# PEER gate construction: number format and buffers of the one-hot spread matmuls, home of the transposed gate weights, and how many expert tiles are woven between the batches

A Trainium2 kernel in raw Bass, reviewed for correctness before it was run.

## The reference

~~~python
import jax
import jax.numpy as jnp
from jax import lax
import numpy as np
D_MODEL = 1024
BATCH = 1
SEQ = 256
DEPTH = 2
HGRN_HEADS = 4
HGRN_DIM = 128
HGRN_WIDTH = HGRN_HEADS * HGRN_DIM
RET_HEADS = 4
RET_DIM = 128
RET_WIDTH = RET_HEADS * RET_DIM
SWA_Q_HEADS = 8
SWA_KV_HEADS = 2
SWA_DIM = 64
SWA_Q_WIDTH = SWA_Q_HEADS * SWA_DIM
SWA_KV_WIDTH = SWA_KV_HEADS * SWA_DIM
WINDOW = 128
SWA_BLOCK = 128
N_BRANCHES = 3
CHUNK = 64
ROPE_THETA = 10000.0
N_MEM = 256
X_HEADS = 4
X_DIM = D_MODEL // X_HEADS
PEER_HEADS = 8
PEER_N_KEYS = 128
PEER_N_EXPERTS = PEER_N_KEYS * PEER_N_KEYS
PEER_TOPK = 16
PEER_QDIM = 256
PEER_HALF = PEER_QDIM // 2
PEER_TOK_BLOCK = 128
EPS = 1e-6
NEG_BIG = -1e30
TINY = 1e-30
IN_SIZES = (HGRN_WIDTH,) * 4 + (RET_WIDTH,) * 4 + (SWA_Q_WIDTH, SWA_KV_WIDTH, SWA_KV_WIDTH, N_BRANCHES * D_MODEL)
IN_COLS = int(sum(IN_SIZES))
IN_SPLITS = tuple(int(c) for c in np.cumsum(IN_SIZES)[:-1])
kernel_name = 'hybrid_hgrn2_retnet_swa_peer'
def rmsnorm(x, g):
    xf = x.astype(jnp.float32)
    y = xf * lax.rsqrt(jnp.mean(xf * xf, axis=-1, keepdims=True) + EPS)
    if g is not None:
        y = y * g.astype(jnp.float32)
    return y.astype(x.dtype)
def rope(a, pos, inv_freq):
    ang = pos.astype(jnp.float32)[:, :, None, None] * inv_freq
    cos, sin = jnp.cos(ang), jnp.sin(ang)
    a1, a2 = jnp.split(a.astype(jnp.float32), 2, axis=-1)
    return jnp.concatenate([a1 * cos - a2 * sin, a2 * cos + a1 * sin], axis=-1).astype(a.dtype)
def split_heads(a, n):
    return a.reshape(a.shape[0], a.shape[1], n, -1)
def bhtd(a):
    return jnp.swapaxes(a, 1, 2)
def to_chunks(a):
    b, h, t, d = a.shape
    return jnp.moveaxis(a.reshape(b, h, t // CHUNK, CHUNK, d), 2, 0)
def from_chunks(a):
    n, b, h, c, d = a.shape
    return jnp.moveaxis(a, 0, 2).reshape(b, h, n * c, d)
def hgrn2_chunkwise(q, k, v, log_f):
    f32 = jnp.float32
    b, h, t, dk = q.shape
    dv = v.shape[-1]
    causal = jnp.tril(jnp.ones((CHUNK, CHUNK), dtype=bool))[:, :, None]
    def step(state, inp):
        qc, kc, vc, gc = inp
        cum = jnp.cumsum(gc, axis=2)
        o_inter = jnp.einsum('bhtk,bhkv->bhtv', qc * jnp.exp(cum), state)
        rel = jnp.where(causal, cum[:, :, :, None, :] - cum[:, :, None, :, :], NEG_BIG)
        scores = jnp.einsum('bhtk,bhsk,bhtsk->bhts', qc, kc, jnp.exp(rel))
        o = o_inter + jnp.einsum('bhts,bhsv->bhtv', scores, vc)
        last = cum[:, :, -1:, :]
        state = jnp.exp(last[:, :, 0, :, None]) * state + jnp.einsum('bhsk,bhsv->bhkv', kc * jnp.exp(last - cum), vc)
        return state, o
    s0 = jnp.zeros((b, h, dk, dv), f32)
    xs = tuple(to_chunks(a.astype(f32)) for a in (q, k, v, log_f))
    _, o = lax.scan(step, s0, xs)
    return from_chunks(o).astype(q.dtype)
def retention_chunkwise(q, k, v, log_gamma):
    f32 = jnp.float32
    b, h, t, dk = q.shape
    dv = v.shape[-1]
    idx = jnp.arange(CHUNK, dtype=f32)
    rel = idx[:, None] - idx[None, :]
    decay = jnp.exp(jnp.where(rel >= 0, log_gamma[:, None, None] * rel, NEG_BIG))
    q_decay = jnp.exp(log_gamma[:, None] * (idx + 1.0))[:, :, None]
    k_decay = jnp.exp(log_gamma[:, None] * (CHUNK - 1.0 - idx))[:, :, None]
    c_decay = jnp.exp(log_gamma * CHUNK)[:, None, None]
    def step(state, inp):
        qc, kc, vc = inp
        o_inter = jnp.einsum('bhtk,bhkv->bhtv', qc, state) * q_decay
        scores = jnp.einsum('bhtk,bhsk->bhts', qc, kc) * decay
        o = o_inter + jnp.einsum('bhts,bhsv->bhtv', scores, vc)
        state = c_decay * state + jnp.einsum('bhsk,bhsv->bhkv', kc * k_decay, vc)
        return state, o
    s0 = jnp.zeros((b, h, dk, dv), f32)
    xs = tuple(to_chunks(a.astype(f32)) for a in (q, k, v))
    _, o = lax.scan(step, s0, xs)
    return from_chunks(o).astype(q.dtype)
def swa_sink_attention(q, k, v, sinks):
    f32 = jnp.float32
    b, hq, t, dh = q.shape
    hkv = k.shape[1]
    g = hq // hkv
    nb = t // SWA_BLOCK
    qb = q.reshape(b, hkv, g, nb, SWA_BLOCK, dh)
    def band(a):
        ab = a.reshape(b, hkv, nb, SWA_BLOCK, dh)
        prev = jnp.pad(ab, ((0, 0), (0, 0), (1, 0), (0, 0), (0, 0)))[:, :, :-1]
        return jnp.concatenate([prev, ab], axis=3)
    kw, vw = band(k), band(v)
    s = jnp.einsum('bhgnqd,bhnkd->bhgnqk', qb, kw).astype(f32) * (dh ** -0.5)
    qi = jnp.arange(SWA_BLOCK)[:, None] + SWA_BLOCK
    ki = jnp.arange(2 * SWA_BLOCK)[None, :]
    rel = qi - ki
    in_window = (rel >= 0) & (rel < WINDOW)
    has_prev = (jnp.arange(nb) > 0)[:, None, None] | (ki >= SWA_BLOCK)[None]
    s = jnp.where(in_window[None] & has_prev, s, NEG_BIG)
    sink = sinks.astype(f32).reshape(1, hkv, g, 1, 1, 1)
    m = jnp.maximum(jnp.max(s, axis=-1, keepdims=True), sink)
    p = jnp.exp(s - m)
    denom = jnp.sum(p, axis=-1, keepdims=True) + jnp.exp(sink - m)
    o = jnp.einsum('bhgnqk,bhnkd->bhgnqd', p / denom, vw.astype(f32))
    return o.reshape(b, hq, t, dh).astype(q.dtype)
def memory_cross_attention(h, m, wq, wk, wv, wo):
    b, t, d = h.shape
    nm = m.shape[1]
    q = (h @ wq).reshape(b, t, X_HEADS, X_DIM)
    k = (m @ wk).reshape(b, nm, X_HEADS, X_DIM)
    v = (m @ wv).reshape(b, nm, X_HEADS, X_DIM)
    s = jnp.einsum('bthd,bmhd->bhtm', q, k).astype(jnp.float32) * (X_DIM ** -0.5)
    p = jax.nn.softmax(s, axis=-1)
    o = jnp.einsum('bhtm,bmhd->bthd', p, v.astype(jnp.float32)).reshape(b, t, d).astype(h.dtype)
    return o @ wo
def peer_ffn(h, wq, sub_keys, u_tab, v_tab):
    f32 = jnp.float32
    b, t, d = h.shape
    q = (h @ wq).reshape(b, t, PEER_HEADS, 2, PEER_HALF)
    s = jnp.einsum('bthpd,phnd->bthpn', q, sub_keys).astype(f32)
    sv, si = lax.top_k(s, PEER_TOPK)
    cand = (sv[..., 0, :, None] + sv[..., 1, None, :]).reshape(b, t, PEER_HEADS, PEER_TOPK * PEER_TOPK)
    cv, ci = lax.top_k(cand, PEER_TOPK)
    e1 = jnp.take_along_axis(si[..., 0, :], ci // PEER_TOPK, axis=-1)
    e2 = jnp.take_along_axis(si[..., 1, :], ci % PEER_TOPK, axis=-1)
    n_blk = (b * t) // PEER_TOK_BLOCK
    n_sel = PEER_HEADS * PEER_TOPK
    idx = (e1 * PEER_N_KEYS + e2).reshape(n_blk, PEER_TOK_BLOCK, n_sel)
    gate = jax.nn.softmax(cv, axis=-1).reshape(n_blk, PEER_TOK_BLOCK, n_sel)
    hb = h.reshape(n_blk, PEER_TOK_BLOCK, d)
    def block(args):
        hh, ii, gg = args
        act = jax.nn.gelu(jnp.einsum('td,ted->te', hh, u_tab[ii]).astype(f32), approximate=False)
        return jnp.einsum('te,ted->td', gg * act, v_tab[ii].astype(f32)).astype(hh.dtype)
    return lax.map(block, (hb, idx, gate)).reshape(b, t, d)
def setup_inputs(seed: int = 0) -> dict:
    key = jax.random.key(seed)
    ks = jax.random.split(key, 24)
    f32 = jnp.float32
    nrm = lambda k, shape, scale: jax.random.normal(k, shape, f32) * scale
    gain = lambda k, shape: 1.0 + 0.02 * jax.random.normal(k, shape, f32)
    offset = jax.random.randint(ks[2], (BATCH, 1), 0, 4096, dtype=jnp.int32)
    positions = offset + jnp.arange(SEQ, dtype=jnp.int32)[None, :]
    return {
        'x': nrm(ks[0], (BATCH, SEQ, D_MODEL), 1.0),
        'mem': nrm(ks[1], (BATCH, N_MEM, D_MODEL), 1.0),
        'positions': positions,
        'ln_mix': gain(ks[3], (DEPTH, D_MODEL)),
        'w_in': nrm(ks[4], (DEPTH, D_MODEL, IN_COLS), D_MODEL ** -0.5),
        'lb_param': nrm(ks[5], (DEPTH, HGRN_WIDTH), 1.0),
        'hgrn_norm': gain(ks[6], (DEPTH, HGRN_WIDTH)),
        'swa_sinks': nrm(ks[7], (DEPTH, SWA_Q_HEADS), 0.5),
        'w_br_hgrn': nrm(ks[8], (DEPTH, HGRN_WIDTH, D_MODEL), HGRN_WIDTH ** -0.5),
        'w_br_ret': nrm(ks[9], (DEPTH, RET_WIDTH, D_MODEL), RET_WIDTH ** -0.5),
        'w_br_swa': nrm(ks[10], (DEPTH, SWA_Q_WIDTH, D_MODEL), SWA_Q_WIDTH ** -0.5),
        'w_out': nrm(ks[11], (DEPTH, D_MODEL, D_MODEL), D_MODEL ** -0.5),
        'ln_xq': gain(ks[12], (DEPTH, D_MODEL)),
        'ln_xkv': gain(ks[13], (DEPTH, D_MODEL)),
        'w_xq': nrm(ks[14], (DEPTH, D_MODEL, D_MODEL), D_MODEL ** -0.5),
        'w_xk': nrm(ks[15], (DEPTH, D_MODEL, D_MODEL), D_MODEL ** -0.5),
        'w_xv': nrm(ks[16], (DEPTH, D_MODEL, D_MODEL), D_MODEL ** -0.5),
        'w_xo': nrm(ks[17], (DEPTH, D_MODEL, D_MODEL), D_MODEL ** -0.5),
        'ln_ffn': gain(ks[18], (DEPTH, D_MODEL)),
        'peer_wq': nrm(ks[19], (DEPTH, D_MODEL, PEER_HEADS * PEER_QDIM), D_MODEL ** -0.5),
        'peer_keys': nrm(ks[20], (DEPTH, 2, PEER_HEADS, PEER_N_KEYS, PEER_HALF), PEER_HALF ** -0.5),
        'peer_u': nrm(ks[21], (DEPTH, PEER_N_EXPERTS, D_MODEL), D_MODEL ** -0.5),
        'peer_v': nrm(ks[22], (DEPTH, PEER_N_EXPERTS, D_MODEL), PEER_HEADS ** -0.5),
        'ln_final': gain(ks[23], (D_MODEL,)),
    }
def reference(x, mem, positions, ln_mix, w_in, lb_param, hgrn_norm, swa_sinks, w_br_hgrn, w_br_ret, w_br_swa, w_out, ln_xq, ln_xkv, w_xq, w_xk, w_xv, w_xo, ln_ffn, peer_wq, peer_keys, peer_u, peer_v, ln_final):
    f32 = jnp.float32
    b, t, d = x.shape
    swa_inv_freq = ROPE_THETA ** (-jnp.arange(0, SWA_DIM, 2, dtype=f32) / SWA_DIM)
    ret_inv_freq = ROPE_THETA ** (-jnp.linspace(0.0, 1.0, RET_DIM // 2, dtype=f32))
    log_gamma = jnp.log(1.0 - 2.0 ** (-5.0 - jnp.arange(RET_HEADS, dtype=f32)))
    lb_sm = jax.nn.softmax(lb_param.astype(f32), axis=0)
    lower = jnp.cumsum(lb_sm, axis=0) - lb_sm[0]
    for l in range(DEPTH):
        h = rmsnorm(x, ln_mix[l])
        (hq, hf, hi, hg, rq, rk, rv, rg, sq, sk, sv, gate_logits) = jnp.split(h @ w_in[l], IN_SPLITS, axis=-1)
        lb = lower[l]
        z = hf.astype(f32)
        f_gate = lb + (1.0 - lb) * jax.nn.sigmoid(z)
        log_f = jnp.log(jnp.maximum(f_gate, TINY))
        k_in = (1.0 - lb) * jax.nn.sigmoid(-z)
        qa = bhtd(split_heads(jax.nn.silu(hq), HGRN_HEADS)) * (HGRN_DIM ** -0.5)
        oa = hgrn2_chunkwise(qa, bhtd(split_heads(k_in, HGRN_HEADS)), bhtd(split_heads(hi, HGRN_HEADS)), bhtd(split_heads(log_f, HGRN_HEADS)))
        oa = rmsnorm(bhtd(oa).reshape(b, t, HGRN_WIDTH), hgrn_norm[l]) * jax.nn.silu(hg)
        y_a = oa @ w_br_hgrn[l]
        qb = bhtd(rope(split_heads(rq, RET_HEADS), positions, ret_inv_freq))
        kb = bhtd(rope(split_heads(rk, RET_HEADS), positions, ret_inv_freq)) * (RET_DIM ** -0.5)
        ob = retention_chunkwise(qb, kb, bhtd(split_heads(rv, RET_HEADS)), log_gamma)
        ob = rmsnorm(bhtd(ob), None).reshape(b, t, RET_WIDTH) * jax.nn.silu(rg)
        y_b = ob @ w_br_ret[l]
        qc = bhtd(rope(split_heads(sq, SWA_Q_HEADS), positions, swa_inv_freq))
        kc = bhtd(rope(split_heads(sk, SWA_KV_HEADS), positions, swa_inv_freq))
        oc = swa_sink_attention(qc, kc, bhtd(split_heads(sv, SWA_KV_HEADS)), swa_sinks[l])
        y_c = bhtd(oc).reshape(b, t, SWA_Q_WIDTH) @ w_br_swa[l]
        gates = jax.nn.sigmoid(gate_logits.reshape(b, t, N_BRANCHES, d))
        mixed = gates[:, :, 0] * y_a + gates[:, :, 1] * y_b + gates[:, :, 2] * y_c
        x = x + mixed @ w_out[l]
        x = x + memory_cross_attention(rmsnorm(x, ln_xq[l]), rmsnorm(mem, ln_xkv[l]), w_xq[l], w_xk[l], w_xv[l], w_xo[l])
        x = x + peer_ffn(rmsnorm(x, ln_ffn[l]), peer_wq[l], peer_keys[l], peer_u[l], peer_v[l])
    return rmsnorm(x, ln_final)
_drawn_inputs = setup_inputs
def setup_inputs(seed=0):
    import zlib
    import numpy as np
    out = dict(_drawn_inputs(seed))
    spreads = {}
    factors = {'swa_sinks': 4.165, 'ln_xq': 3.651, 'ln_xkv': 3.042, 'ln_final': 2.904}
    for name, (base, spread) in spreads.items():
        noise = np.random.default_rng([zlib.crc32(name.encode()), seed]).standard_normal(out[name].shape)
        drawn = base * np.exp(spread * noise) if base else spread * noise
        out[name] = jnp.asarray(drawn.astype(out[name].dtype))
    for name, factor in factors.items():
        out[name] = (out[name] * factor).astype(out[name].dtype)
    return out
~~~

## The kernel before

This version passed the check below.

Parts that the change does not touch are left out, as marked.

~~~python
from contextlib import ExitStack
import numpy as np
import concourse.bass as bass
from concourse import mybir
ALU = mybir.AluOpType
ACT = mybir.ActivationFunctionType
AX = mybir.AxisListType
F32 = mybir.dt.float32
F32R = mybir.dt.float32r
BF16 = mybir.dt.bfloat16
I32 = mybir.dt.int32
U32 = mybir.dt.uint32
P = 128
D = 1024
KC = D // P
T = 256
NT = T // P
DEPTH = 2
EPS = 1e-6
TINY = 1e-30
NEG_BIG = -1e30
HEADS = 4
SWA_DIM = 64
N_MEM = 256
XH = 4
PH = 8
TOPK = 16
NK = 128
SLOTS = 4
AHEAD = 96
BATCH = 4
CHUNK = 16
CHUNKS = T // CHUNK
BATCHES = T // BATCH
GB = 8
PURE = 9
MIXED = 2
ALONE = PURE * SLOTS + 2
WOVEN = 24
TURN = 2 * AHEAD - NK
G_RQ, G_RK, G_RV, G_RG, G_SQ, G_SKV, G_HF, G_HQ, G_HI, G_HG = range(10)
G_GATE = 10
G_BR0, G_LATE, G_BR1, G_BR2 = 15, 16, 17, 18
G_BR = (G_BR0, G_BR1, G_BR2)
G_OUT, G_XK, G_XQ, G_XV, G_XO = 19, 21, 23, 25, 27
G_WQ = 29
G_AHEAD = 33
G_MAIN = G_AHEAD + AHEAD // SLOTS
N_MAIN = (NK - AHEAD) // 2
G_TAIL = G_MAIN + N_MAIN
N_TAIL = AHEAD // SLOTS
GROUPS = G_TAIL + N_TAIL
T_RQ, T_RV, T_RG, T_SQ, T_SKV, T_HF, T_HQ, T_HI, T_HG, T_GATE = 0, 8, 12, 16, 20, 24, 28, 32, 36, 40
T_LATE = 64
T_BR = (60, 68, 72)
T_OUT, T_XK, T_XQ, T_XV, T_XO, T_WQ, TILES = 76, 84, 92, 100, 108, 116, 132
P_RV, P_SV, P_HI, P_XV, PAIRS = 0, 2, 3, 5, 9
SQUARES = KC + KC + KC // 2
GATES_OF = (0, KC, 2 * KC)
LEVELS = (0, 1, 2, 4, 8, 16, 32, 64, 128)
CHAIN = 146
def lay_constants():
# ... lines 63 to 67 left out
    freq = np.stack([np.tile(ret, 2), np.tile(swa, 4)], 1)
# ... lines 69 to 95 left out
def build(nc, a):
    ctx = ExitStack()
    with ctx:
        def sb(name, shape, dt=F32):
            return ctx.enter_context(nc.sbuf_tensor(name, shape, dt))
        sems = {}
        def sem(name):
            if name not in sems:
                sems[name] = ctx.enter_context(nc.semaphore(name))
# ... lines 105 to 110 left out
        with nc.sbuf_tensor("o_r", [P, 6144], F32R) as o_r:
            pass
        o_f = sb("o_f", [P, 6144])
        freq = sb("freq", [P, 2])
        ident = sb("ident", [P, P])
        iota = sb("iota", [P, P], BF16)
        iota_f = sb("iota_f", [P, P])
        ones = sb("ones", [P, P])
        zeros = sb("zeros", [P, P], BF16)
        smalls = sb("smalls", [P, DEPTH, 44])
        small = sb("small", [P, 44])
        gains = {"mix": 0, "xq": 8, "xkv": 16, "ffn": 24}
        hgain = small[:, 32:36]
        sink = small[:, 36:44]
        lower_all = sb("lower_all", [P, DEPTH, HEADS])
        low = sb("low", [P, HEADS])
        oml = sb("oml", [P, HEADS])
        gfin = sb("gfin", [P, KC])
        eps_pair = sb("eps", [P, 2])
        eps, spare = eps_pair[:, 0:1], eps_pair[:, 1:2]
        rinv = sb("rinv", [P, T])
        minv = sb("minv", [P, N_MEM])
        negm = sb("negm", [P, 8])
        mx = sb("mx", [P, 8])
        rsum = sb("rsum", [P, 8])
        esink = sb("esink", [P, 8])
        with nc.sbuf_tensor("arena_r", [P, 27392], F32R) as arena_r:
            pass
        arena = sb("arena", [P, 27392])
        def part(at, *shape, dt=F32, of=arena):
            n = int(np.prod(shape)) // (2 if dt is BF16 else 1)
            v = of[:, at:at + n]
            if of is arena and dt is not F32:
                v = v.bitcast(dt)
            if len(shape) == 1:
                return v
            names = "abcd"[:len(shape)]
            return v.rearrange(f"p ({' '.join(names)}) -> p {' '.join(names)}",
                               **{k: n for k, n in zip(names, shape)})
        rq = part(0, HEADS, T)
        rk = part(1024, HEADS, T)
        rtmp = part(2048, HEADS, T)
        st = part(3072, HEADS, 3 * P)
        rv = part(4608, NT, 512)
        rg = part(5632, HEADS, T)
        rgs = part(6656, HEADS, T)
        hf = part(7680, HEADS, T)
        hq = part(8704, HEADS, T)
        hi = part(9728, NT, 512)
# ... lines 160 to 192 left out
        mem = part(24832, KC, N_MEM)
        kT = part(11776, KC, N_MEM)
        xv = part(18688, NT, D)
        keys = part(20736, 2 * PH, NK)
        actv = part(0, AHEAD, T)
        kscore = part(10240, 2, NT, SLOTS, NK)
        pq = part(14336, 2 * SLOTS, T)
        cand = part(16640, PH, TOPK * TOPK)
        candw = part(18688, PH, TOPK * TOPK)
        hot = part(20736, P, TOPK, dt=BF16)
        cidx = part(21760, PH, TOPK, dt=U32)
        cij = part(21888, 2, P, dt=U32)
        cijb = part(22144, 2, P, dt=BF16)
        cbest = part(22272, NT, PH, TOPK)
        gsum = part(22528, NT, PH)
        work = part(22784, NT, SLOTS, NK)
        best = part(23808, NT, PH, 2, TOPK)
        idx = part(24320, NT, PH, 2, TOPK, dt=U32)
        idxb = part(24832, NT, PH, 2, TOPK, dt=BF16)
        sel = part(22784, NT, 3, P)
        col2 = part(26624, T)
        w_head_r = part(26880, T, of=arena_r)
        one1 = part(5120, 2, BATCH, P, of=o_r)
        one2 = part(24576, 2, BATCH, 2, P, of=arena_r)
        stage = part(1024, 2, NK, CHUNK, of=o_f)
        gate_tiles = part(1024, 2, CHUNKS, GB, CHUNK, of=o_f)
        y_rows = part(0, NT, D)
        product = part(24576, T)
        lbp = part(P, DEPTH, HEADS)
        branch_r = [part(0, 3, HEADS, T, of=o_r), part(3072, 3, HEADS, T, of=o_r)]
        mn_r = [part(0, KC, N_MEM, of=o_r), part(2048, KC, N_MEM, of=o_r)]
        xo_r = mn_r
        hr = [h_r[:, 0], h_r[:, 1]]
        gated_r = [part(0, 2, T, of=o_r), part(512, 2, T, of=o_r)]
        bank = ctx.enter_context(nc.psum_tensor("banks", [P, 8, 512], F32))
        four = bank[:, 0:4, :]
        w_pair = bank[:, 2, :].rearrange("p (u t) -> p u t", u=2)
        mixed_2 = part(1024, 2, T)
        mixed = [mixed_2 if s == 2 else bank[:, s, :].rearrange("p (c t) -> p c t", c=2) for s in range(SLOTS)]
        def pview(b, banks, pattern, **k):
            return bank[:, b:b + banks, :].rearrange("p b n -> p (b n)").rearrange(pattern, **k)
        def tile_out(n):
            return bank[:, 4 + n % 2, 0:T]
        def batches_of(q):
            n = BATCHES // MIXED
            return range(min(n, q * n // (WOVEN - 2)), min(n, (q + 1) * n // (WOVEN - 2)))
        def bc(ap, axis, n):
            s = list(ap.shape)
            s.insert(axis, n)
            return ap.unsqueeze(axis).to_broadcast(s)
        def loaded(eng, g, s):
            eng.wait_ge(sem(f"slot{s}_loaded"), (g + 1) * 16)
        def used(eng, g, s):
            eng.wait_ge(sem(f"slot{s}_used"), g + 2)
        block = ctx.enter_context(nc.Block())
        @block.sync
        def _(sp):
            sp.dma_start(lbp, a["lb"]).then_inc(sem("lb_loaded"), 16)
            for k in range(0, KC, 2):
                sp.dma_start(x[:, k:k + 2, :], a["x"][:, k:k + 2, :]).then_inc(sem(f"x{k}_loaded"), 16)
            for dst, src in ((smalls[:, :, :], a["small"]), (freq[:, :], a["c_freq"]), (ident[:, :], a["c_ident"]),
                             (iota_f[:, :], a["c_iota"]), (gfin[:, :], a["gfin"])):
                sp.dma_start(dst, src).then_inc(sem("consts"), 16)
            def load(g, s):
                sp.dma_start(ring[:, s, :], a["stream"][bass.ds(g * SLOTS + s, 1)].rearrange("a p n -> (a p) n")
                             ).then_inc(sem(f"slot{s}_loaded"), 16)
            for s in range(SLOTS):
# ... lines 260 to 263 left out
            with sp.Fori(0, DEPTH) as l:
                def gate_tile(j, parity):
                    sp.wait_ge(sem("multiplied"), l * NK + j * GB - GB)
                    sp.dma_start(gate_tiles[:, parity], a["gates"][:, :, bass.ds(j * GB, GB), :].rearrange("c p b t -> p c b t")
                                 ).then_inc(sem(f"gate{parity}_loaded"), 16)
                def refills(g, slots=range(SLOTS)):
                    for s in slots:
                        refill(l * GROUPS + g, s)
                with sp.Fori(1, G_MAIN + 1) as g:
                    refills(g)
                for parity in range(2):
                    sp.wait_ge(sem(f"gates_kept{parity}"), l * 128 + 144)
                sp.dma_start(gate_tiles[:, 0], a["gates"][:, :, 0:GB, :].rearrange("c p b t -> p c b t")
                             ).then_inc(sem("gate0_loaded"), 16)
# ... lines 278 to 308 left out
        N_CONST = 5 * 16
        @block.gpsimd
        def _(pool):
            def low_part(g, s):
                pool.wait_ge(sem(f"high{s}"), g + 1)
                pool.tensor_tensor(w_lo[:, s, :], ring[:, s, :], w_hi[:, s, :], ALU.subtract
                                   ).then_inc(sem(f"low{s}"), 1)
            low_part(0, 0)
# ... lines 317 to 324 left out
        def _(pe):
            pe.wait_ge(sem("setup_dve"), 1)
            pe.sem_inc(sem("spread"), 2)
            for s in range(SLOTS):
                pe.sem_inc(sem(f"slot{s}_used"), 1)
            def rms_sums(src, chunks, ready, at, out):
                pe.wait_ge(ready, at)
                for k in range(chunks):
                    m = pe.matmul(out, ones[:, :], src[:, k, :], start=(k == 0), stop=(k == chunks - 1))
                return m
            def rms_pairs(at, b=6):
                for k in range(KC):
                    if k % 2 == 0:
                        pe.wait_ge(sem("squared"), at + k // 2 + 1)
                    m = pe.matmul(bank[:, b, 0:T], ones[:, :], square[:, k, :], start=(k == 0), stop=(k == KC - 1))
                m.then_inc(sem("summed"), 1)
            rms_pairs(0)
            pe.wait_ge(sem("consts"), N_CONST)
            with pe.Fori(0, DEPTH) as l:
# ... lines 344 to 560 left out
                def square_sum(k):
                    pe.wait_ge(sem("squared"), l * SQUARES + KC // 2 + KC + k + 1)
                    return pe.matmul(bank[:, 6, 0:T], ones[:, :],
                                     square[:, k, :] if isinstance(k, int) else
                                     square[:, bass.ds(k, 1), :].rearrange("p a t -> p (a t)"),
                                     start=False, stop=True, skip_group_check=True)
                pe.matmul(bank[:, 6, 0:T], zeros[:, :], bc(zeros[:, :], 1, 2), start=True, stop=True)
                with pe.Fori(0, 2) as i:
                    for s in range(SLOTS):
# ... lines 570 to 574 left out
                def key_scores(i, r):
                    pe.wait_ge(sem("bank_free"), l * TILES + T_WQ + (i * 2 + r + 1) * SLOTS + 2)
                    pe.wait_ge(sem("keys_out"), l * 4 + i * 2 + r + 1)
                    for t in range(NT):
                        for k in range(SLOTS):
                            m = pe.matmul(bank[:, 2 * r + t, k * P:(k + 1) * P],
                                          pq[:, r * SLOTS + k, t * P:(t + 1) * P],
                                          keys[:, bass.ds((i * 2 + r) * SLOTS + k, 1), :].rearrange("p a n -> p (a n)"),
                                          start=True, stop=True)
                    m.then_inc(sem("keys_scored"), 1)
                ev("keys_loaded", 16, 16)
                settle()
                with pe.Fori(0, 2) as i:
# ... lines 588 to 593 left out
                    key_scores(i, 1)
                def up(g, s, b, parity):
                    wait_tile(g, s)
                    pe.wait_ge(sem("up_free"), l * NK + b + 1)
                    for k in range(KC):
                        m = product3(tile_out(parity), weights(s, k), [v[:, k, :] for v in hr], k == 0, k == KC - 1)
                    m.then_inc(sem(f"slot{s}_used"), 1)
                def up_group(i):
                    for s in range(SLOTS):
                        up(G_AHEAD + i, s, i * SLOTS + s, s)
                settle()
                with pe.Fori(0, PURE) as i:
                    up_group(i)
                def selection_turn(t):
                    ev("selected", t + 1, NT)
                    for n in range(3):
                        m = pe.transpose(bank[:, t, n * P:(n + 1) * P], sel[:, t, n, :], ident[:, :])
                    m.then_inc(sem("sel_turned"), 1)
                ev("keys_out", 6, 4)
                for t in range(NT):
                    selection_turn(t)
                    up(G_AHEAD + PURE, t, PURE * SLOTS + t, t)
                def spread(j, parity):
                    pe.wait_ge(sem("hot_ready"), l * BATCHES + j + 1)
                    pe.wait_ge(sem("spread_free"), l * BATCHES + j + 1)
                    for t in range(BATCH):
                        for u in range(2):
                            m = pe.matmul(bank[:, 6 + parity, t * P:(t + 1) * P], one1[:, parity, t, :],
                                          one2[:, parity, t, u, :], start=(u == 0), stop=(u == 1))
                    m.then_inc(sem("spread"), 1)
                settle()
                with pe.Fori(0, MIXED) as i:
                    for q in range(WOVEN):
                        for j in batches_of(q):
                            spread(i * (BATCHES // MIXED) + j, j % 2)
                        up(G_AHEAD + PURE + (q + 2) // SLOTS + i * (WOVEN // SLOTS), (q + 2) % SLOTS,
                           ALONE + q + i * WOVEN, q)
                ev("sel_turned_out", 2, 2)
                for b in range(4):
                    pe.matmul(bank[:, b, :], zeros[:, :], bc(zeros[:, :], 1, 4), start=True, stop=True)
                for q in range(ALONE + MIXED * WOVEN, AHEAD):
                    up(G_AHEAD + q // SLOTS, q % SLOTS, q, q)
                def down(g, s, n, parity):
                    wait_tile(g, s)
                    pe.wait_ge(sem("gated"), l * NK + n + 1)
                    for t in range(NT):
                        for u, v in ((0, 0), (1, 0), (0, 1)):
                            for half in range(2):
                                m = pe.matmul(bank[:, 2 * t + half, :], gated_r[v][:, parity, t * P:(t + 1) * P],
                                              (w_hi, w_lo)[u][:, s, half * 512:(half + 1) * 512],
                                              start=False, stop=True, skip_group_check=True)
                        m.then_inc(sem(f"slot{s}_used") if t else sem("down_half"), 1)
                settle()
# ... lines 647 to 665 left out
        def _(act):
            def high_part(g, s):
                loaded(act, g, s)
                act.activation(w_hi[:, s, :], ring[:, s, :], ACT.Copy).then_inc(sem(f"high{s}"), 1)
            act.wait_ge(sem("lb_shifted"), 1)
            act.activation(lbp, lower_all[:, :, :], ACT.Exp).then_inc(sem("lb_exp"), 1)
# ... lines 672 to 679 left out
            act.sem_inc(sem("spread_free"), 2)
            for parity in range(2):
                act.sem_inc(sem(f"gates_kept{parity}"), 16)
            def take_root(n, b=6):
                act.wait_ge(sem("summed"), n + 1)
# ... lines 685 to 688 left out
            with act.Fori(0, DEPTH) as l:
# ... lines 690 to 693 left out
                def split_next(g, s):
                    used(act, l * GROUPS + g, s)
                    high_part(l * GROUPS + g + 1, s)
                def parts(src, dst, made, at, per, done):
                    ev(made, at, per)
                    act.activation(dst, src, ACT.Copy).then_inc(sem(done), 1)
                def high_parts(n):
                    for k in range(KC):
# ... lines 702 to 711 left out
                def evac(g, s, dst):
                    used(act, l * GROUPS + g, s)
                    act.activation(dst, tile_out(s).rearrange("p (a t) -> p a t", a=dst.shape[1]), ACT.Copy
                                   ).then_inc(sem("bank_free"), 1)
                    high_part(l * GROUPS + g + 1, s)
# ... lines 717 to 725 left out
                def by_feature(dst):
                    return lambda n: dst[:, bass.ds(n, 1), :]
                def evac_pair(g, s, pair, dst, cols=2 * P):
                    ev("token_half", pair + 1, PAIRS)
                    act.activation(dst(0), tile_out(0)[:, 0:cols], ACT.Copy).then_inc(sem("bank_free"), 1)
                    used(act, l * GROUPS + g, s)
                    act.activation(dst(1), tile_out(1)[:, 0:cols], ACT.Copy).then_inc(sem("bank_free"), 1)
                    act.sem_inc(sem(f"slot{s + 1}_used"), 1)
                    high_part(l * GROUPS + g + 1, s)
                    high_part(l * GROUPS + g + 1, s + 1)
                def evac_tokens(g, pair, dst, n0=0):
                    for s in (0, 2):
                        evac_pair(g, s, pair + s // 2,
                                  lambda t: dst[:, t, bass.ds((n0 + s) * P, 2 * P)])
                evac_groups(G_RQ, 2, by_feature(part(0, 8, T)))
                ev("angles", 4, 4)
# ... lines 742 to 770 left out
                def window_turned(half):
                    ev("win_turned", half + 1, 2)
                    act.activation(wpt, bank[:, 0:4, 0:3 * P], ACT.Copy).then_inc(sem("win_turned_out"), 1)
                def window_out(half):
                    ev("win_summed", half + 1, 2)
# ... lines 776 to 823 left out
                def scores_across():
                    ev("level_scored", 9, 9)
                    act.activation(st[:, :, P:2 * P], bank[:, 2, :].rearrange("p (h t) -> p h t", h=HEADS), ACT.Copy
                                   ).then_inc(sem("cross_out"), 1)
                def gates_on(g0, n):
# ... lines 829 to 869 left out
                for k in range(KC):
# ... lines 871 to 873 left out
                    if k == 5:
                        evac(G_XK + 1, 0, by_feature(kT)(4))
                act.dma_start(keys, a["keys"][bass.ds(l, 1)].rearrange("a p g n -> (a p) g n")
                              ).then_inc(sem("keys_loaded"), 16)
                for s in range(1, SLOTS):
# ... lines 879 to 887 left out
                for hd in range(XH):
                    ev("x_turned", hd + 1, XH)
                    act.activation(xpt[:, hd], bank[:, hd, :].rearrange("p (c t) -> p c t", c=2), ACT.Copy
                                   ).then_inc(sem("x_turned_out"), 1)
                for b in range(4):
# ... lines 893 to 899 left out
                with act.Fori(0, 2) as i:
                    def scores_out(r):
                        act.wait_ge(sem("keys_scored"), l * 4 + i * 2 + r + 1)
                        act.wait_ge(sem("keys_read"), l * 4 + i * 2 + r + 1)
                        act.activation(kscore[:, r], bank[:, 2 * r:2 * r + 2, :].rearrange("p t (k n) -> p t k n", k=SLOTS),
                                       ACT.Copy).then_inc(sem("keys_out"), 1)
                    evac_group(G_WQ + i * 2, by_feature(pq))
                    for k in range(SLOTS):
                        evac(G_WQ + i * 2 + 1, k, by_feature(pq)(SLOTS + k))
                        if k == 1:
                            scores_out(0)
                    scores_out(1)
                def gelu(g, s, parity, slot):
                    used(act, l * GROUPS + g, s)
                    act.activation(actv[:, slot, :] if isinstance(slot, int) else
                                   actv[:, bass.ds(slot, 1), :].rearrange("p a t -> p (a t)"),
                                   tile_out(parity), ACT.Gelu).then_inc(sem("up_free"), 1)
                    high_part(l * GROUPS + g + 1, s)
                def gelu_group(i):
                    for s in range(SLOTS):
                        gelu(G_AHEAD + i, s, s, i * SLOTS + s)
                with act.Fori(0, PURE - 1) as i:
                    gelu_group(i)
                ev("cand_max", NT, NT)
                act.activation(cbest, cbest, ACT.Exp).then_inc(sem("cand_exp"), 1)
                gelu_group(PURE - 1)
                for t in range(NT):
                    ev("sel_turned", t + 1, 2)
                    act.activation(w_head_r[:, t * P:(t + 1) * P], bank[:, t, 2 * P:3 * P], ACT.Copy)
                    act.activation(col2[:, t * P:(t + 1) * P], bank[:, t, P:2 * P], ACT.Copy
                                   ).then_inc(sem("sel_turned_out"), 1)
                    gelu(G_AHEAD + PURE, t, t, PURE * SLOTS + t)
                ev("keys_read", 6, 4)
                def spread_out(j, parity, chunk, at):
                    act.wait_ge(sem("spread"), l * BATCHES + j + 3)
                    act.activation(chunk[:, :, at:at + BATCH],
                                   bank[:, 6 + parity, :].rearrange("p (t b) -> p b t", t=BATCH), ACT.Copy
                                   ).then_inc(sem("spread_free"), 1)
                per_chunk = CHUNK // BATCH
                with act.Fori(0, MIXED) as i:
                    for q in range(WOVEN):
                        for j in batches_of(q):
                            kept = sem(f"gates_kept{j // per_chunk % 2}")
                            chunk = stage[:, j // per_chunk % 2]
                            if j % per_chunk == 0:
                                act.wait_ge(kept, l * 128 + i * 64 + j // per_chunk // 2 * 16 + 16)
                            spread_out(i * (BATCHES // MIXED) + j, j % 2, chunk, j % per_chunk * BATCH)
                            if j % per_chunk == per_chunk - 1:
                                act.wait_ge(sem("spread_free"), l * BATCHES + i * (BATCHES // MIXED) + j + 3)
                                act.dma_start(a["gates"][bass.ds(i * (CHUNKS // MIXED) + j // per_chunk, 1)].rearrange(
                                    "c p b t -> (c p) b t"), chunk).then_inc(kept, 16)
                        gelu(G_AHEAD + PURE + (q + 2) // SLOTS + i * (WOVEN // SLOTS), (q + 2) % SLOTS, q,
                             ALONE + q + i * WOVEN)
                for q in range(ALONE + MIXED * WOVEN, AHEAD):
                    gelu(G_AHEAD + q // SLOTS, q % SLOTS, q, q)
                def gated_high(m, parity):
                    act.wait_ge(sem("multiplied"), l * NK + m + 1)
                    act.activation(gated_r[0][:, parity, :], product, ACT.Copy
                                   ).then_inc(sem("gated_high"), 1)
                gated_high(0, 0)
# ... lines 960 to 970 left out
                with act.Fori(0, N_TAIL - 1) as i:
                    tail(i, False)
                tail(N_TAIL - 1, True)
                act.activation(spare[:, :], eps[:, :], ACT.Sqrt)
                def y_out(t, half):
                    act.activation(y_rows[:, t, half * 512:(half + 1) * 512], bank[:, 2 * t + half, :], ACT.Copy
                                   ).then_inc(sem(f"y_out{t}{half}"), 1)
                ev("down_half", NK, NK)
# ... lines 979 to 990 left out
        def _(dve):
            chained = [0]
            def link(ins):
                chained[0] += 1
                ins.then_inc(sem("setup_chain"), 1)
                dve.wait_ge(sem("setup_chain"), chained[0])
            dve.memset(eps[:, :], EPS)
# ... lines 998 to 1004 left out
            for d in range(DEPTH):
                link(dve.tensor_tensor(lower_all[:, d, :], lbp[:, d, :], top, ALU.subtract))
            dve.sem_inc(sem("lb_shifted"), 1)
            dve.wait_ge(sem("lb_exp"), 1)
# ... lines 1009 to 1017 left out
            for d in range(DEPTH):
                link(dve.tensor_tensor(lower_all[:, d, :], lower_all[:, d, :], lbp[:, 0, :], ALU.subtract))
            dve.wait_ge(sem("consts"), N_CONST)
            link(dve.tensor_copy(iota[:, :], iota_f[:, :]))
            def scaled(n, gain, done, then=None):
                dve.wait_ge(sem("rooted"), n + 1)
# ... lines 1024 to 1032 left out
            with dve.Fori(0, DEPTH) as l:
                chained = [0]
                def link(ins):
                    chained[0] += 1
                    ins.then_inc(sem("chain"), 1)
                    dve.wait_ge(sem("chain"), l * CHAIN + chained[0])
                def ev(name, n=1, per=1):
# ... lines 1040 to 1042 left out
                def out_of_banks(n):
                    dve.wait_ge(sem("bank_free"), l * TILES + n + 2)
                def low_of(dst, src, hi, high, at, per, done):
                    ev(high, at, per)
                    dve.tensor_tensor(dst, src, hi, ALU.subtract).then_inc(sem(done), 1)
                def normalised(n, gain):
                    def low(k):
                        low_of(hr[1][:, k, :], h[:, k, :], hr[0][:, k, :], "h_high", n * KC + k + 1, 3 * KC, "h_ready")
                    scaled(l * 3 + n, gain, "h_made", low)
                link(dve.tensor_copy(small[:, :], smalls[:, bass.ds(l, 1), :].rearrange("p a n -> p (a n)")))
                link(dve.tensor_copy(low[:, :], lower_all[:, bass.ds(l, 1), :].rearrange("p a n -> p (a n)")))
                link(dve.tensor_scalar(oml[:, :], low[:, :], -1.0, 1.0, ALU.mult, ALU.add))
# ... lines 1055 to 1146 left out
                def span_of(m):
                    c = halves(cum, m)
                    dve.tensor_tensor(halves(span, m)[:, :, 0, :], bc(c[:, :, 0, m - 1], 2, m), c[:, :, 0, :],
                                      ALU.subtract).then_inc(sem("span_ready"), 1)
                def take_level(i):
                    ev("level_scored", i + 1, 9)
# ... lines 1153 to 1205 left out
                for hd in range(HEADS):
                    ins = dve.tensor_scalar(hgs[:, hd, :], hgs[:, hd, :], hgain[:, hd:hd + 1], None, ALU.mult)
                link(ins)
                ev("hgrn_squared")
                summed = pview(6, 2, "p (h t) -> p h t", h=HEADS)
# ... lines 1211 to 1215 left out
                link(dve.reciprocal(rinv[:, :], rinv[:, :]))
                dve.tensor_tensor(hgo, summed, bc(rinv[:, :], 1, HEADS), ALU.mult).then_inc(sem("hgrn_out"), 1)
                gate_branch(1, (0,))
                low_of(branch_r[1][:, 2, :, :], hgo, branch_r[0][:, 2, :, :], "branch_high", 4, 4, "branch_low")
# ... lines 1220 to 1230 left out
                def add_tiles(g0, n0):
                    with dve.Fori(0, 2) as i:
                        for s in range(SLOTS):
                            used(dve, l * GROUPS + g0 + i, s)
                            o = x[:, bass.ds(i * SLOTS + s, 1), :].rearrange("p a t -> p (a t)")
                            dve.tensor_tensor(o, o, tile_out(s), ALU.add).then_inc(sem("bank_free"), 1)
                    out_of_banks(n0 + 2 * SLOTS)
# ... lines 1238 to 1242 left out
                link(dve.reciprocal(rsum[:, :], rsum[:, :]))
                dve.tensor_tensor(xp, xp, bc(rsum[:, :], 2, N_MEM), ALU.mult).then_inc(sem("x_probs"), 1)
                xs = four.rearrange("p b (c m) -> p (b c) m", c=2)
                for b in range(4):
# ... lines 1247 to 1274 left out
                for t in range(NT):
                    link(dve.tensor_copy(idxb[:, t], idx[:, t]))
                    link(dve.tensor_tensor(cand.rearrange("p h (i j) -> p h i j", i=TOPK),
                                           bc(best[:, t, :, 0, :], 3, TOPK), bc(best[:, t, :, 1, :], 2, TOPK), ALU.add))
                    top16([(cbest[:, t, hd], cidx[:, hd], cand[:, hd], candw[:, hd]) for hd in range(PH)])
                    link(dve.tensor_copy(gsum[:, t], cbest[:, t, :, 0]))
                    dve.tensor_tensor(cbest[:, t], cbest[:, t], bc(gsum[:, t], 2, TOPK), ALU.subtract
                                      ).then_inc(sem("cand_max"), 1)
                    cflat = cidx.rearrange("p h k -> p (h k)")
                    dve.tensor_single_scalar(cij[:, 0, :], cflat, 4, ALU.logical_shift_right)
                    link(dve.tensor_single_scalar(cij[:, 1, :], cflat, 15, ALU.bitwise_and))
                    link(dve.tensor_copy(cijb, cij))
                    for side in range(2):
                        link(dve.tensor_tensor(hot, bc(cijb[:, side, :], 2, TOPK), bc(iota[:, 0:TOPK], 1, P), ALU.is_equal))
                        hot4 = hot.rearrange("p (h k) i -> p h k i", h=PH)
                        link(dve.tensor_tensor(hot4, hot4, bc(idxb[:, t, :, side, :], 2, TOPK), ALU.mult))
                        link(dve.tensor_reduce(sel[:, t, side, :], hot, AX.X, ALU.add))
                        if t == NT - 1:
                            if side == 0:
                                ev("cand_exp")
                                link(dve.tensor_reduce(gsum, cbest, AX.X, ALU.add))
                                link(dve.reciprocal(gsum, gsum))
                            dve.tensor_tensor(sel[:, side, 2, :].rearrange("p (h k) -> p h k", h=PH), cbest[:, side],
                                              bc(gsum[:, side], 2, TOPK), ALU.mult).then_inc(sem("selected"), 1)
                def one_hots(i, j, parity):
                    dve.wait_ge(sem("spread"), l * BATCHES + i * (BATCHES // MIXED) + j + 1)
                    dve.tensor_tensor(one1[:, parity], bc(iota_f[:, :], 1, BATCH),
                                      bc(bank[:, bass.ds(i, 1), j * BATCH:(j + 1) * BATCH].rearrange("p a t -> p (a t)"), 2, P),
                                      ALU.is_equal)
                    for t in range(BATCH):
                        at = bass.ds(i * P + j * BATCH + t, 1)
                        ins = dve.scalar_tensor_tensor(one2[:, parity, t], bc(iota_f[:, :], 1, 2), col2[:, at],
                                                       w_pair[:, :, at].to_broadcast([P, 2, P]), ALU.is_equal, ALU.mult)
                    ins.then_inc(sem("hot_ready"), 1)
                def low_part(g, s):
                    dve.wait_ge(sem(f"high{s}"), l * GROUPS + g + 1)
                    dve.tensor_tensor(w_lo[:, s, :], ring[:, s, :], w_hi[:, s, :], ALU.subtract
                                      ).then_inc(sem(f"low{s}"), 1)
                settle()
                with dve.Fori(0, MIXED) as i:
                    dve.wait_ge(sem("sel_turned_out"), l * NT + i + 1)
                    at = bass.ds(i * P, P)
                    dve.tensor_tensor(w_pair[:, 1, at], bank[:, bass.ds(i, 1), 2 * P:3 * P].rearrange("p a t -> p (a t)"),
                                      w_head_r[:, at], ALU.subtract)
                    dve.tensor_copy(w_pair[:, 0, at], w_head_r[:, at]).then_inc(sem("weights_split"), 1)
                    dve.wait_ge(sem("weights_split"), l * MIXED + i + 1)
                    for q in range(WOVEN):
                        for j in batches_of(q):
                            one_hots(i, j, j % 2)
                def multiply(m, slot, parity, b):
                    a3 = actv[:, slot, :] if isinstance(slot, int) else \
                        actv[:, bass.ds(slot, 1), :].rearrange("p a t -> p (a t)")
                    if not (isinstance(m, int) and m == 0):
                        dve.wait_ge(sem("gated"), l * NK + m)
                    dve.tensor_tensor(product.rearrange("p (c t) -> p c t", c=CHUNKS),
                                      a3.rearrange("p (c t) -> p c t", c=CHUNKS), gate_tiles[:, parity, :, b, :], ALU.mult
                                      ).then_inc(sem("multiplied"), 1)
                def gated_low(m, parity):
                    dve.wait_ge(sem("gated_high"), l * NK + m + 1)
                    dve.tensor_tensor(gated_r[1][:, parity, :], product, gated_r[0][:, parity, :],
                                      ALU.subtract).then_inc(sem("gated"), 1)
                settle()
                low_part(G_MAIN, 0)
                low_part(G_MAIN, 1)
                dve.wait_ge(sem("up_free"), l * NK + AHEAD + 2)
                ev("gate0_loaded", 16, 128)
                multiply(0, TURN, 0, 0)
# ... lines 1342 to 1352 left out
                with dve.Fori(0, N_MAIN // 8 - 1) as i:
                    main(i, False)
                main(N_MAIN // 8 - 1, True)
                settle()
                low_part(G_TAIL, 2)
# ... lines 1358 to 1372 left out
                with dve.Fori(0, N_TAIL // 4 - 1) as i:
                    tail(i, False)
                tail(N_TAIL // 4 - 1, True)
                for s in range(SLOTS):
                    used(dve, l * GROUPS + GROUPS - 1, s)
# ... lines 1378 to 1386 left out
def kernel(x, mem, positions, ln_mix, w_in, lb_param, hgrn_norm, swa_sinks, w_br_hgrn, w_br_ret, w_br_swa, w_out,
# ... lines 1388 to 1441 left out
    aps = {n: nc.dram_tensor(f"in_{n}", v.shape, mybir.dt.from_np(v.dtype), kind="ExternalInput").ap()
           for n, v in arrays.items()}
    aps["gates"] = nc.dram_tensor("gates_dram", (CHUNKS, P, NK, CHUNK), F32, kind="Internal").ap()
    aps["out"] = nc.dram_tensor("out_dram", (P, KC, T), F32, kind="ExternalOutput").ap()
# ... lines 1446 to 1450 left out
~~~

## The change

The gate matrix for each token comes from a product of two one-hot matrices, one carrying the gate weights. The edit keeps those one-hots in plain fp32, so a token needs one matmul instead of two over a head/tail split of its weight. ScalarE copies the transposed weights into two spare PSUM banks, one per token block, for VectorE to read directly. The split and its semaphore disappear, and each of the two woven loops now carries 20 up-projection tiles.

~~~diff
--- before.py
+++ after.py
@@ -35,9 +35,9 @@
 GB = 8
 PURE = 9
 MIXED = 2
 ALONE = PURE * SLOTS + 2
-WOVEN = 24
+WOVEN = 20
 TURN = 2 * AHEAD - NK
 G_RQ, G_RK, G_RV, G_RG, G_SQ, G_SKV, G_HF, G_HQ, G_HI, G_HG = range(10)
 G_GATE = 10
 G_BR0, G_LATE, G_BR1, G_BR2 = 15, 16, 17, 18
@@ -133,10 +133,8 @@
         negm = sb("negm", [P, 8])
         mx = sb("mx", [P, 8])
         rsum = sb("rsum", [P, 8])
         esink = sb("esink", [P, 8])
-        with nc.sbuf_tensor("arena_r", [P, 27392], F32R) as arena_r:
-            pass
         arena = sb("arena", [P, 27392])
         def part(at, *shape, dt=F32, of=arena):
             n = int(np.prod(shape)) // (2 if dt is BF16 else 1)
             v = of[:, at:at + n]
@@ -210,11 +208,10 @@
         idx = part(24320, NT, PH, 2, TOPK, dt=U32)
         idxb = part(24832, NT, PH, 2, TOPK, dt=BF16)
         sel = part(22784, NT, 3, P)
         col2 = part(26624, T)
-        w_head_r = part(26880, T, of=arena_r)
-        one1 = part(5120, 2, BATCH, P, of=o_r)
-        one2 = part(24576, 2, BATCH, 2, P, of=arena_r)
+        one1 = part(24576, 2, BATCH, P)
+        one2 = part(25600, 2, BATCH, P)
         stage = part(1024, 2, NK, CHUNK, of=o_f)
         gate_tiles = part(1024, 2, CHUNKS, GB, CHUNK, of=o_f)
         y_rows = part(0, NT, D)
         product = part(24576, T)
@@ -225,9 +222,9 @@
         hr = [h_r[:, 0], h_r[:, 1]]
         gated_r = [part(0, 2, T, of=o_r), part(512, 2, T, of=o_r)]
         bank = ctx.enter_context(nc.psum_tensor("banks", [P, 8, 512], F32))
         four = bank[:, 0:4, :]
-        w_pair = bank[:, 2, :].rearrange("p (u t) -> p u t", u=2)
+        w_sel = bank[:, 2:4, 0:P]
         mixed_2 = part(1024, 2, T)
         mixed = [mixed_2 if s == 2 else bank[:, s, :].rearrange("p (c t) -> p c t", c=2) for s in range(SLOTS)]
         def pview(b, banks, pattern, **k):
             return bank[:, b:b + banks, :].rearrange("p b n -> p (b n)").rearrange(pattern, **k)
@@ -616,11 +613,10 @@
                 def spread(j, parity):
                     pe.wait_ge(sem("hot_ready"), l * BATCHES + j + 1)
                     pe.wait_ge(sem("spread_free"), l * BATCHES + j + 1)
                     for t in range(BATCH):
-                        for u in range(2):
-                            m = pe.matmul(bank[:, 6 + parity, t * P:(t + 1) * P], one1[:, parity, t, :],
-                                          one2[:, parity, t, u, :], start=(u == 0), stop=(u == 1))
+                        m = pe.matmul(bank[:, 6 + parity, t * P:(t + 1) * P], one1[:, parity, t, :], one2[:, parity, t, :],
+                                      start=True, stop=True)
                     m.then_inc(sem("spread"), 1)
                 settle()
                 with pe.Fori(0, MIXED) as i:
                     for q in range(WOVEN):
@@ -924,9 +920,9 @@
                 act.activation(cbest, cbest, ACT.Exp).then_inc(sem("cand_exp"), 1)
                 gelu_group(PURE - 1)
                 for t in range(NT):
                     ev("sel_turned", t + 1, 2)
-                    act.activation(w_head_r[:, t * P:(t + 1) * P], bank[:, t, 2 * P:3 * P], ACT.Copy)
+                    act.activation(w_sel[:, t, :], bank[:, t, 2 * P:3 * P], ACT.Copy)
                     act.activation(col2[:, t * P:(t + 1) * P], bank[:, t, P:2 * P], ACT.Copy
                                    ).then_inc(sem("sel_turned_out"), 1)
                     gelu(G_AHEAD + PURE, t, t, PURE * SLOTS + t)
                 ev("keys_read", 6, 4)
@@ -1302,23 +1298,18 @@
                                       bc(bank[:, bass.ds(i, 1), j * BATCH:(j + 1) * BATCH].rearrange("p a t -> p (a t)"), 2, P),
                                       ALU.is_equal)
                     for t in range(BATCH):
                         at = bass.ds(i * P + j * BATCH + t, 1)
-                        ins = dve.scalar_tensor_tensor(one2[:, parity, t], bc(iota_f[:, :], 1, 2), col2[:, at],
-                                                       w_pair[:, :, at].to_broadcast([P, 2, P]), ALU.is_equal, ALU.mult)
+                        ins = dve.scalar_tensor_tensor(one2[:, parity, t, :], iota_f[:, :], col2[:, at],
+                                                       w_sel[:, bass.ds(i, 1), j * BATCH + t:j * BATCH + t + 1].rearrange("p a t -> p (a t)").to_broadcast([P, P]), ALU.is_equal, ALU.mult)
                     ins.then_inc(sem("hot_ready"), 1)
                 def low_part(g, s):
                     dve.wait_ge(sem(f"high{s}"), l * GROUPS + g + 1)
                     dve.tensor_tensor(w_lo[:, s, :], ring[:, s, :], w_hi[:, s, :], ALU.subtract
                                       ).then_inc(sem(f"low{s}"), 1)
                 settle()
                 with dve.Fori(0, MIXED) as i:
                     dve.wait_ge(sem("sel_turned_out"), l * NT + i + 1)
-                    at = bass.ds(i * P, P)
-                    dve.tensor_tensor(w_pair[:, 1, at], bank[:, bass.ds(i, 1), 2 * P:3 * P].rearrange("p a t -> p (a t)"),
-                                      w_head_r[:, at], ALU.subtract)
-                    dve.tensor_copy(w_pair[:, 0, at], w_head_r[:, at]).then_inc(sem("weights_split"), 1)
-                    dve.wait_ge(sem("weights_split"), l * MIXED + i + 1)
                     for q in range(WOVEN):
                         for j in batches_of(q):
                             one_hots(i, j, j % 2)
                 def multiply(m, slot, parity, b):
~~~

## The check

The check is the build for the chip, then a run in the instruction-level simulator with its race detector on. The run must end, and the outputs must be finite and agree with the reference within bounds. The ways it can end:

A. it passes
B. a data race: two accesses to the same memory (SBUF, PSUM or DRAM) that nothing orders, a PSUM bank conflict among them
C. a semaphore race: a wait that different increments can meet, or an increment or clear that is not ordered with a wait and can change what the wait sees
D. deadlock or hang: instructions wait on each other for ever, whether the build finds the cycle, the simulator stops, or the run times out
E. NaN or inf turns up in an output or on the way
F. wrong values: finite, but they differ from the reference by more than the check allows
G. a read of memory that was never written or still holds another tile's data, or an access out of bounds
H. the build refuses the kernel: no space, an operand or instruction that the hardware rules do not allow, or a check of the builder such as low-precision accumulation
I. the chip stops the program with an error

## The review, before the run

**SBUF buffers.** `one1` is 2·4·128 = 1024 words at 24576..25600, and `one2` is 1024 words at 25600..26624. `col2` starts at 26624 and `actv` ends at 96·256 = 24576, so all four are disjoint. The pair covers exactly the words of the old `one2`.
- `idx` (24320..24832) and `idxb` (24832..25088) lie partly under `one1`. Only VectorE uses them, and the `link` waits behind those uses stand before the one-hot loop.
- `product` overlaps `one1` parity 0. Its first write waits for `up_free` at `l * NK + AHEAD + 2`. That means all 96 gelus are done, hence every earlier PE spread.
- `mem` in the next layer falls on words the same spread matmuls already read before the change.

**Reuse of the one-hots.** VectorE waits for `spread >= l*64 + 32i + j + 1`. PE pre-increments by 2, so batch j-2 has been read before its parity is overwritten. PE waits for `hot_ready`, raised by the last of the four writes. These counts are unchanged.

**PSUM.** `w_sel` is columns 0..127 of banks 2 and 3. Their previous users are the key scores. PE passes `ev("keys_out", 6, 4)` before the transposes, and ScalarE waits on `sel_turned` before writing, so the banks are free.
- For t=0 ScalarE reads bank 0 and writes bank 2. For t=1 it reads bank 1 and writes bank 3.
- VectorE with i=0 starts after the first `sel_turned_out` and reads banks 0 and 2. It may overlap PE or ScalarE on banks 1 and 3, but never shares a bank with them.
- The `w_sel` copy has no increment, but the `col2` copy behind it on the same in-order engine does. The old `w_head_r` copy relied on the same thing.
- PE's zeroing of banks 0–3 comes after its last spread. That spread waited for `hot_ready` at l·64+64, so every VectorE read of the banks is over.
- Up tiles use banks 4/5 and spreads use 6/7.

**WOVEN = 20.** `batches_of` divides by 18. q = 0..17 cover all 32 batches with at most two per q, and q = 18, 19 are empty.
- Tile 38 + q + 20i is group 9 + (q+2)//4 + 5i and slot (q+2)%4, as `up` and `gelu` both write it. 20 is divisible by 4 and even, so slots and bank parity stay aligned.
- The remainder runs from 38 + 40 = 78 to 95, the same on PE and ScalarE.
- The ahead tiles raise `up_free` by 96 per layer. `spread_free` and `gates_kept` depend only on j.

**Deadlock.** PE and ScalarE walk q in the same order. PE needs `spread_free` from batch j-2, which ScalarE gives without a later PE instruction. VectorE's second trip starts with the wait for `sel_turned_out` 2, which ScalarE raises before its mixed loop.

**Chain counts.** The removed VectorE lines used `weights_split`, not `link`, so `CHAIN = 146` still holds.

**Operands.** `scalar_tensor_tensor` has one PSUM tensor input, as the Trainium skill's PSUM page requires, and a [P,1] SBUF scalar. The slice [P,1,1] is rearranged to [P,1] and broadcast to [P,P]. Its column is at most 31·4+3 = 127. ScalarE's PSUM write is fp32, so it is legal. Both matmul operands are fp32.

**Zero regions.** Each spread matmul is a complete group (`start=True, stop=True`). A later start in the same bank clears bits and leaves data, as that page states, so the four columns survive.

**Numerics.** fp32 one-hots with an unsplit weight are at least as accurate as the old pair. The fp32 copies and transposes carry the indices unchanged.

**Least trusted place.** Removing `arena_r` would break the build if an omitted layout line still used it. The other split operands shown live in `o_r` or `h_r`, so this looks unlikely. Next is the rearrange of two size-one dimensions with a register offset, which resembles the accepted `bank[:, bass.ds(i, 1), ...]` form.

A 88%, B 4%, C 1%, D 1%, E 1%, F 2%, G 1%, H 2%, I 0%

Forecast: A

## The result

The version passed the check. It also gave the right result on a Trainium2 chip.

## An earlier try

An earlier version of this change failed with a data race:

~~~text
PsumBankConflict: PSUM bank conflict (core 0): Activation WRITE(banks) and the earlier DVE READ(banks) both use PSUM bank 2, partitions 0-31, and nothing orders them: the earlier instruction is DVE instruction #546 and engine Activation is only synchronized with DVE instructions through #539. Two engines may not access one 2048-byte PSUM bank within the same 32-partition quadrant at the same time, reads included and whether or not their bytes overlap (here partitions 0-127 on DVE and 0-127 on Activation): the bank is one single-ported RAM per partition and the hardware does not arbitrate. On trn2 the NEFF runs to completion and NRT reports TRAINIUM_NC_ERROR_TYPE_PSUM_COLLISION (NRT_EXEC_COMPLETED_WITH_ERR, code 1004), a colliding read can return corrupted data and a colliding Activation or DVE write is mostly dropped; measured for every pairing of a PE write, an Activation read or write and a DVE read or write in one block, clean across quadrants and across banks. Order the two with a semaphore wait, or put them on different banks. (neuron-cc's scheduler fences such pairs, in a pass concourse does not run; Tile serializes the accesses to each PSUM bank.)
[cut]
~~~

From that version to this one:

~~~diff
--- before.py
+++ after.py
@@ -217,19 +217,19 @@
         product = part(24576, T)
         lbp = part(P, DEPTH, HEADS)
         branch_r = [part(0, 3, HEADS, T, of=o_r), part(3072, 3, HEADS, T, of=o_r)]
         mn_r = [part(0, KC, N_MEM, of=o_r), part(2048, KC, N_MEM, of=o_r)]
         xo_r = mn_r
         hr = [h_r[:, 0], h_r[:, 1]]
         gated_r = [part(0, 2, T, of=o_r), part(512, 2, T, of=o_r)]
         bank = ctx.enter_context(nc.psum_tensor("banks", [P, 8, 512], F32))
         four = bank[:, 0:4, :]
-        w_sel = bank[:, 2, 0:T]
+        w_sel = bank[:, 2:4, 0:P]
         mixed_2 = part(1024, 2, T)
         mixed = [mixed_2 if s == 2 else bank[:, s, :].rearrange("p (c t) -> p c t", c=2) for s in range(SLOTS)]
         def pview(b, banks, pattern, **k):
             return bank[:, b:b + banks, :].rearrange("p b n -> p (b n)").rearrange(pattern, **k)
         def tile_out(n):
             return bank[:, 4 + n % 2, 0:T]
         def batches_of(q):
             n = BATCHES // MIXED
             return range(min(n, q * n // (WOVEN - 2)), min(n, (q + 1) * n // (WOVEN - 2)))
@@ -915,19 +915,19 @@
                     for s in range(SLOTS):
                         gelu(G_AHEAD + i, s, s, i * SLOTS + s)
                 with act.Fori(0, PURE - 1) as i:
                     gelu_group(i)
                 ev("cand_max", NT, NT)
                 act.activation(cbest, cbest, ACT.Exp).then_inc(sem("cand_exp"), 1)
                 gelu_group(PURE - 1)
                 for t in range(NT):
                     ev("sel_turned", t + 1, 2)
-                    act.activation(w_sel[:, t * P:(t + 1) * P], bank[:, t, 2 * P:3 * P], ACT.Copy)
+                    act.activation(w_sel[:, t, :], bank[:, t, 2 * P:3 * P], ACT.Copy)
                     act.activation(col2[:, t * P:(t + 1) * P], bank[:, t, P:2 * P], ACT.Copy
                                    ).then_inc(sem("sel_turned_out"), 1)
                     gelu(G_AHEAD + PURE, t, t, PURE * SLOTS + t)
                 ev("keys_read", 6, 4)
                 def spread_out(j, parity, chunk, at):
                     act.wait_ge(sem("spread"), l * BATCHES + j + 3)
                     act.activation(chunk[:, :, at:at + BATCH],
                                    bank[:, 6 + parity, :].rearrange("p (t b) -> p b t", t=BATCH), ACT.Copy
                                    ).then_inc(sem("spread_free"), 1)
@@ -1294,19 +1294,19 @@
                                               bc(gsum[:, side], 2, TOPK), ALU.mult).then_inc(sem("selected"), 1)
                 def one_hots(i, j, parity):
                     dve.wait_ge(sem("spread"), l * BATCHES + i * (BATCHES // MIXED) + j + 1)
                     dve.tensor_tensor(one1[:, parity], bc(iota_f[:, :], 1, BATCH),
                                       bc(bank[:, bass.ds(i, 1), j * BATCH:(j + 1) * BATCH].rearrange("p a t -> p (a t)"), 2, P),
                                       ALU.is_equal)
                     for t in range(BATCH):
                         at = bass.ds(i * P + j * BATCH + t, 1)
                         ins = dve.scalar_tensor_tensor(one2[:, parity, t, :], iota_f[:, :], col2[:, at],
-                                                       w_sel[:, at].to_broadcast([P, P]), ALU.is_equal, ALU.mult)
+                                                       w_sel[:, bass.ds(i, 1), j * BATCH + t:j * BATCH + t + 1].rearrange("p a t -> p (a t)").to_broadcast([P, P]), ALU.is_equal, ALU.mult)
                     ins.then_inc(sem("hot_ready"), 1)
                 def low_part(g, s):
                     dve.wait_ge(sem(f"high{s}"), l * GROUPS + g + 1)
                     dve.tensor_tensor(w_lo[:, s, :], ring[:, s, :], w_hi[:, s, :], ALU.subtract
                                       ).then_inc(sem(f"low{s}"), 1)
                 settle()
                 with dve.Fori(0, MIXED) as i:
                     dve.wait_ge(sem("sel_turned_out"), l * NT + i + 1)
                     for q in range(WOVEN):
~~~

## Which parts matter

Each of these was run through the same check:

- the change without its part at lines 39 to 39 (from `WOVEN = 24`) of the kernel before: passed the check
- the change without its part at lines 620 to 622 (from `for u in range(2):`) of the kernel before: was refused by the build ("IndexError: too many indices for AP: access pattern is 4-dimensional, but 5 were indexed /   line 1438, in kernel: build(nc, aps) /   line 321, in build: @block.tensor")

## Why

The change holds because ScalarE and VectorE never use one PSUM bank at the same time while the gate weights are handed over, and because the buffer and loop counts still fit.

**The bank of the weights.** ScalarE's loop over `t` writes `w_sel[:, t, :]` and then `col2`. Only the second copy carries `.then_inc(sem("sel_turned_out"), 1)`. VectorE's trip `i` waits for `l * NT + i + 1`, so its trip 0 may start while ScalarE is still at `t = 1`. Before its `t = 1` copies ScalarE waits for `ev("sel_turned", t + 1, 2)`, which PE raises. PE in turn waits on `selected`, and VectorE raises both of those before its one-hot loop. Nothing holds ScalarE's second copy behind VectorE's reads in trip 0.

With `w_sel = bank[:, 2:4, 0:P]` that overlap is harmless. VectorE reads banks 0 and 2 while ScalarE reads bank 1 and writes bank 3. PE's second transposes go to bank 1.

The earlier try had `w_sel = bank[:, 2, 0:T]`. There the `t = 1` copy, which writes columns 128 to 255 of bank 2, could run while VectorE was reading columns 0 to 127 of it. The detector reported an Activation write and an earlier DVE read on "PSUM bank 2", with "nothing orders them" and "whether or not their bytes overlap". The only edit since is the layout of `w_sel`, and it removed the report. The old kernel had no such pair, because ScalarE put the head of the weight into SBUF (`w_head_r`) and only VectorE wrote `w_pair` in bank 2.

**The end of the banks' use.** PE zeroes banks 0 to 3 after its last spread. That spread waits for `hot_ready` at `l * BATCHES + 64`, and the increment sits on the last `scalar_tensor_tensor` of the batch. All VectorE reads of `w_sel` are therefore over.

**SBUF.** `one1` takes words 24576 to 25600, `one2` 25600 to 26624, and `col2` starts at 26624. `actv` ends at 24576. `product` shares words with `one1`. Its first write waits for `up_free` at `l * NK + AHEAD + 2`; the 96th up-projection behind that count follows every spread in PE's order. A `one1` placed lower in the arena would share words with `actv` (not run).

**Matmul and shape.** `one2` lost its dimension of two, and `spread` lost its inner loop. These must go together: with the old loop kept, the build stopped with "IndexError: too many indices for AP". Each spread now has `start=True, stop=True`, so it overwrites its own columns.

**WOVEN.** With 20, `batches_of` divides 32 batches over `q` = 0 to 17. The two trips cover tiles 38 to 77, and the remainder runs from 78 to 95. A value that is not a multiple of `SLOTS` would break the group index `i * (WOVEN // SLOTS)`: with 22, trip 1 would name group offset 14 and slot 2 for tile 60, which belongs to offset 15, slot 0 (not run). The run with 24 kept also passed, so the smaller number is not needed for correctness.

**Operands.** `scalar_tensor_tensor` has one tensor input in PSUM; `iota_f` and `col2` are in SBUF.

**Not settled.** The tool message does not name the source line of the Activation write; that it was the `t = 1` copy is inferred from the code and the diff. The size of the numerical change from the head/tail split to plain fp32 is not shown, only that the result is within bounds. The lines left out, `settle()` among them, are taken on trust.

## On a chip

A simulator pass does not by itself show what the chip computes; this version also gave the right result on a Trainium2 chip. For the earlier try, the tool message and the Trainium skill's page "PSUM — Partial Sum Buffer" say that such a collision ends with status 1004 and can return corrupted data; no chip run of that try is shown.

## The review in hindsight

The forecast was right. The step that decided it is: "VectorE with i=0 starts after the first `sel_turned_out` and reads banks 0 and 2. It may overlap PE or ScalarE on banks 1 and 3, but never shares a bank with them." The earlier try shows that this is a place where the change could break, since one shared bank there was enough to fail.

The emphasis could be stronger. The review names the removal of `arena_r` and a rearrange as the least trusted places, while the split over two banks gets two bullets. It says that the two engines may overlap, but does not spell out that the separation of banks is what protects the second ScalarE copy, since no semaphore holds it behind VectorE's first trip. It also does not note that `WOVEN` could stay at 24, which a run confirms.

## What to carry to other kernels

When a value moves from SBUF into PSUM, list for every bank which engines touch it and whether a semaphore orders each pair, reads included. Disjoint columns of one bank do not help: the earlier try failed on them, and one bank per token block passed. Where a consumer may start after the first of two producer steps, check whether the second step touches a bank that the consumer is already using. When a buffer loses a dimension, change each of its users in the same edit; the build refused a loop that kept the old index.
